# Reworked tail of the feed-forward output: last two weight slots taken tile by tile, last token tile normalised and stored in halves, output DMAs moved to the sync queue

A Trainium2 kernel in raw Bass, reviewed for correctness before it was run.

## The reference

~~~python
import jax, jax.numpy as jnp
from jax import lax
import numpy as np
D_MODEL = 1024
BATCH = 1
SEQ = 512
DEPTH = 1
HEAD_DIM = 64
NORM_EPS = 1e-6
RWKV_HEADS = 8
RWKV_WIDTH = RWKV_HEADS * HEAD_DIM
LORA_DECAY = 64
LORA_AAA = 64
LORA_GATE = 128
RWKV_COLS = 3 * RWKV_WIDTH + LORA_DECAY + LORA_AAA + LORA_GATE
RWKV_SPLITS = (RWKV_WIDTH, 2 * RWKV_WIDTH, 3 * RWKV_WIDTH,
               3 * RWKV_WIDTH + LORA_DECAY, 3 * RWKV_WIDTH + LORA_DECAY + LORA_AAA)
RWKV_GN_EPS = 64e-5
CONV_WIDTH = 512
CONV_K = 3
CONV_COLS = 3 * CONV_WIDTH
ATTN_GROUPS = ((128, 1), (512, 4), (2048, 16))
HEADS_PER_GROUP = 4
ATTN_HEADS = HEADS_PER_GROUP * len(ATTN_GROUPS)
ATTN_WIDTH = ATTN_HEADS * HEAD_DIM
ATTN_COLS = 3 * ATTN_WIDTH
ATTN_OUT_WIDTH = HEADS_PER_GROUP * HEAD_DIM
ALIBI_MAX_EXP = 8.0
N_BRANCH = 3
GATE_COLS = N_BRANCH * D_MODEL
IN_COLS = RWKV_COLS + CONV_COLS + ATTN_COLS + GATE_COLS
IN_SPLITS = (RWKV_COLS, RWKV_COLS + CONV_COLS, RWKV_COLS + CONV_COLS + ATTN_COLS)
BRANCH_ROWS = RWKV_WIDTH + CONV_WIDTH + ATTN_OUT_WIDTH
D_FF = ((8 * D_MODEL + 767) // 768) * 256
kernel_name = "hybrid_rwkv7_shortconv_dilatedattn_gated"
def rmsnorm(x, g):
    xf = x.astype(jnp.float32)
    y = xf * lax.rsqrt(jnp.mean(xf * xf, axis=-1, keepdims=True) + NORM_EPS)
    return (y * g.astype(jnp.float32)).astype(x.dtype)
def token_shift(t):
    return jnp.pad(t, ((0, 0), (1, 0), (0, 0)))[:, :-1]
def rwkv7_step(state, inp):
    r, w, k, v, a, b = inp
    sa = jnp.einsum('bhvk,bhk->bhv', state, a)
    state = state * w[:, :, None, :] + sa[..., None] * b[:, :, None, :] + v[..., None] * k[:, :, None, :]
    y = jnp.einsum('bhvk,bhk->bhv', state, r)
    return state, y
def rwkv7_time_mix(p, mu, w0, w_up, a0, a_up, g_up, k_k, k_a, r_k, ln_w, ln_b):
    bsz, seq, _ = p.shape
    xm = p + (token_shift(p) - p) * mu
    r, k, v, wl, al, gl = jnp.split(xm, RWKV_SPLITS, axis=-1)
    w_log = -jax.nn.softplus(-(w0 + jnp.tanh(wl) @ w_up)) - 0.5
    a = jax.nn.sigmoid(a0 + al @ a_up)
    g = jax.nn.sigmoid(gl) @ g_up
    def heads(t):
        return t.astype(jnp.float32).reshape(bsz, seq, RWKV_HEADS, HEAD_DIM)
    kk = heads(k * k_k)
    kk = kk * lax.rsqrt(jnp.maximum(jnp.sum(kk * kk, axis=-1, keepdims=True), 1e-12))
    k = k * (1 + (a - 1) * k_a)
    rh, kh, vh, ah = heads(r), heads(k), heads(v), heads(a)
    decay = jnp.exp(-jnp.exp(heads(w_log)))
    xs = tuple(jnp.moveaxis(t, 1, 0) for t in (rh, decay, kh, vh, -kk, kk * ah))
    state0 = jnp.zeros((bsz, RWKV_HEADS, HEAD_DIM, HEAD_DIM), jnp.float32)
    _, y = lax.scan(rwkv7_step, state0, xs)
    y = jnp.moveaxis(y, 0, 1)
    mean = jnp.mean(y, axis=-1, keepdims=True)
    var = jnp.mean(jnp.square(y - mean), axis=-1, keepdims=True)
    y = (y - mean) * lax.rsqrt(var + RWKV_GN_EPS)
    y = y * ln_w.astype(jnp.float32).reshape(RWKV_HEADS, HEAD_DIM) + ln_b.astype(jnp.float32).reshape(RWKV_HEADS, HEAD_DIM)
    y = y + jnp.sum(rh * kh * r_k.astype(jnp.float32), axis=-1, keepdims=True) * vh
    return (y.reshape(bsz, seq, RWKV_WIDTH) * g.astype(jnp.float32)).astype(p.dtype)
def short_conv_mix(p, conv_w):
    seq = p.shape[1]
    b_gate, c_gate, xc = jnp.split(p, 3, axis=-1)
    u = jnp.pad(c_gate * xc, ((0, 0), (CONV_K - 1, 0), (0, 0)))
    y = conv_w[0] * u[:, 0:seq] + conv_w[1] * u[:, 1:seq + 1] + conv_w[2] * u[:, 2:seq + 2]
    return b_gate * y
def alibi_slopes():
    return jnp.exp2(-ALIBI_MAX_EXP * jnp.arange(1, ATTN_HEADS + 1, dtype=jnp.float32) / ATTN_HEADS)
def dilated_window_group(q, k, v, slopes, window, dilation):
    bsz, seq, hg, e = q.shape
    blk = window // dilation
    sub_len = seq // dilation
    n_blk = -(-sub_len // blk)
    pad = n_blk * blk - sub_len
    def to_blocks(t):
        t = t.reshape(bsz, sub_len, dilation, hg, e).transpose(0, 2, 1, 3, 4)
        t = jnp.pad(t, ((0, 0), (0, 0), (0, pad), (0, 0), (0, 0)))
        return t.reshape(bsz, dilation, n_blk, blk, hg, e)
    def with_prev(t):
        prev = jnp.pad(t, ((0, 0), (0, 0), (1, 0), (0, 0), (0, 0), (0, 0)))[:, :, :-1]
        return jnp.concatenate([prev, t], axis=3)
    qb = to_blocks(q)
    kc = with_prev(to_blocks(k))
    vc = with_prev(to_blocks(v))
    s = jnp.einsum('bdnqhe,bdnkhe->bdnhqk', qb, kc) * (HEAD_DIM ** -0.5)
    steps = blk + jnp.arange(blk)[:, None] - jnp.arange(2 * blk)[None, :]
    in_window = (steps >= 0) & (steps <= blk)
    exists = (jnp.arange(n_blk)[:, None] > 0) | (jnp.arange(2 * blk)[None, :] >= blk)
    mask = in_window[None] & exists[:, None, :]
    alibi = -slopes[:, None, None] * (steps * dilation).astype(jnp.float32)[None]
    s = jnp.where(mask[None, None, :, None], s + alibi[None, None, None], -jnp.inf)
    m = jnp.max(s, axis=-1, keepdims=True)
    pexp = jnp.exp(s - m)
    l = jnp.sum(pexp, axis=-1, keepdims=True)
    o = jnp.einsum('bdnhqk,bdnkhe->bdnqhe', pexp / l, vc)
    lse = jnp.transpose((m + jnp.log(l))[..., 0], (0, 1, 2, 4, 3))
    def from_blocks(t):
        t = t.reshape((bsz, dilation, n_blk * blk) + t.shape[4:])[:, :, :sub_len]
        t = jnp.moveaxis(t, 1, 2)
        return t.reshape((bsz, seq) + t.shape[3:])
    return from_blocks(o), from_blocks(lse)
def dilated_attention_mix(p):
    bsz, seq, _ = p.shape
    q, k, v = (t.astype(jnp.float32).reshape(bsz, seq, ATTN_HEADS, HEAD_DIM) for t in jnp.split(p, 3, axis=-1))
    slopes = alibi_slopes()
    outs, lses = [], []
    for gi, (window, dilation) in enumerate(ATTN_GROUPS):
        sl = slice(gi * HEADS_PER_GROUP, (gi + 1) * HEADS_PER_GROUP)
        o, lse = dilated_window_group(q[:, :, sl], k[:, :, sl], v[:, :, sl], slopes[sl], window, dilation)
        outs.append(o)
        lses.append(lse)
    o = jnp.stack(outs)
    wts = jax.nn.softmax(jnp.stack(lses), axis=0)
    y = jnp.sum(wts[..., None] * o, axis=0)
    return y.reshape(bsz, seq, ATTN_OUT_WIDTH).astype(p.dtype)
def setup_inputs(seed: int = 0) -> dict:
    key = jax.random.key(seed)
    ks = jax.random.split(key, 32)
    f32 = jnp.float32
    def nrm(k, shape, scale):
        return jax.random.normal(k, shape, f32) * scale
    def gain(k, shape):
        return 1.0 + 0.05 * jax.random.normal(k, shape, f32)
    w_branch = jnp.concatenate([
        nrm(ks[20], (DEPTH, RWKV_WIDTH, D_MODEL), RWKV_WIDTH ** -0.5),
        nrm(ks[21], (DEPTH, CONV_WIDTH, D_MODEL), CONV_WIDTH ** -0.5),
        nrm(ks[22], (DEPTH, ATTN_OUT_WIDTH, D_MODEL), ATTN_OUT_WIDTH ** -0.5)], axis=1)
    return {
        "x": nrm(ks[0], (BATCH, SEQ, D_MODEL), 1.0),
        "norm_mix_pre": gain(ks[1], (DEPTH, D_MODEL)),
        "norm_mix_post": gain(ks[2], (DEPTH, D_MODEL)),
        "norm_ffn_pre": gain(ks[3], (DEPTH, D_MODEL)),
        "norm_ffn_post": gain(ks[4], (DEPTH, D_MODEL)),
        "w_in": nrm(ks[5], (DEPTH, D_MODEL, IN_COLS), D_MODEL ** -0.5),
        "rwkv_mu": jax.random.uniform(ks[6], (DEPTH, RWKV_COLS), f32),
        "rwkv_w0": jax.random.uniform(ks[7], (DEPTH, RWKV_WIDTH), f32, -6.0, 1.0),
        "rwkv_w_up": nrm(ks[8], (DEPTH, LORA_DECAY, RWKV_WIDTH), 0.5 * LORA_DECAY ** -0.5),
        "rwkv_a0": nrm(ks[9], (DEPTH, RWKV_WIDTH), 0.5),
        "rwkv_a_up": nrm(ks[10], (DEPTH, LORA_AAA, RWKV_WIDTH), 0.5 * LORA_AAA ** -0.5),
        "rwkv_g_up": nrm(ks[11], (DEPTH, LORA_GATE, RWKV_WIDTH), LORA_GATE ** -0.5),
        "rwkv_k_k": 0.85 + 0.05 * jax.random.normal(ks[12], (DEPTH, RWKV_WIDTH), f32),
        "rwkv_k_a": gain(ks[13], (DEPTH, RWKV_WIDTH)),
        "rwkv_r_k": nrm(ks[14], (DEPTH, RWKV_HEADS, HEAD_DIM), 0.1),
        "rwkv_ln_w": gain(ks[15], (DEPTH, RWKV_WIDTH)),
        "rwkv_ln_b": nrm(ks[16], (DEPTH, RWKV_WIDTH), 0.02),
        "conv_w": nrm(ks[17], (DEPTH, CONV_K, CONV_WIDTH), CONV_K ** -0.5),
        "w_branch": w_branch,
        "w_out": nrm(ks[23], (DEPTH, D_MODEL, D_MODEL), D_MODEL ** -0.5),
        "w_ffn_in": nrm(ks[24], (DEPTH, D_MODEL, 2 * D_FF), D_MODEL ** -0.5),
        "w_ffn_out": nrm(ks[25], (DEPTH, D_FF, D_MODEL), D_FF ** -0.5),
    }
def reference(x, norm_mix_pre, norm_mix_post, norm_ffn_pre, norm_ffn_post, w_in, rwkv_mu, rwkv_w0,
              rwkv_w_up, rwkv_a0, rwkv_a_up, rwkv_g_up, rwkv_k_k, rwkv_k_a, rwkv_r_k, rwkv_ln_w, rwkv_ln_b,
              conv_w, w_branch, w_out, w_ffn_in, w_ffn_out):
    for l in range(DEPTH):
        h = rmsnorm(x, norm_mix_pre[l])
        proj = h @ w_in[l]
        p_rwkv, p_conv, p_attn, p_gate = jnp.split(proj, IN_SPLITS, axis=-1)
        y_a = rwkv7_time_mix(p_rwkv, rwkv_mu[l], rwkv_w0[l], rwkv_w_up[l], rwkv_a0[l], rwkv_a_up[l],
                             rwkv_g_up[l], rwkv_k_k[l], rwkv_k_a[l], rwkv_r_k[l], rwkv_ln_w[l], rwkv_ln_b[l])
        y_b = short_conv_mix(p_conv, conv_w[l])
        y_c = dilated_attention_mix(p_attn)
        g_a, g_b, g_c = jnp.split(jax.nn.sigmoid(p_gate), N_BRANCH, axis=-1)
        wb = w_branch[l]
        merged = (g_a * (y_a @ wb[:RWKV_WIDTH])
                  + g_b * (y_b @ wb[RWKV_WIDTH:RWKV_WIDTH + CONV_WIDTH])
                  + g_c * (y_c @ wb[RWKV_WIDTH + CONV_WIDTH:]))
        x = x + rmsnorm(merged @ w_out[l], norm_mix_post[l])
        h = rmsnorm(x, norm_ffn_pre[l])
        gate, up = jnp.split(h @ w_ffn_in[l], 2, axis=-1)
        x = x + rmsnorm((jax.nn.silu(gate) * up) @ w_ffn_out[l], norm_ffn_post[l])
    return x
_drawn_inputs = setup_inputs
def setup_inputs(seed=0):
    import zlib
    import numpy as np
    out = dict(_drawn_inputs(seed))
    spreads = {}
    factors = {'rwkv_w_up': 6.137,
     'rwkv_k_k': 3.518,
     'rwkv_k_a': 2.676,
     'rwkv_ln_w': 2.98,
     'rwkv_ln_b': 8.0}
    for name, (base, spread) in spreads.items():
        noise = np.random.default_rng([zlib.crc32(name.encode()), seed]).standard_normal(out[name].shape)
        drawn = base * np.exp(spread * noise) if base else spread * noise
        out[name] = __import__('jax').numpy.asarray(drawn.astype(out[name].dtype))
    for name, factor in factors.items():
        out[name] = (out[name] * factor).astype(out[name].dtype)
    return out
~~~

## The kernel before

This version passed the check below.

Parts that the change does not touch are left out, as marked.

~~~python
import math
from contextlib import ExitStack
import concourse.bass as bass
from concourse import mybir
def hybrid_layer(nc, x, norm_mix_post, norm_ffn_pre, norm_ffn_post, w_in, rwkv_w_up, rwkv_a_up, rwkv_g_up,
                 rwkv_ln_w, rwkv_ln_b, w_branch, w_out, w_ffn_in, w_ffn_out, x_t, channel_params, out, spill):
    F = mybir.dt.float32
    R = mybir.dt.float32r
    I32 = mybir.dt.int32
    ALU = mybir.AluOpType
    ACT = mybir.ActivationFunctionType
    AX = mybir.AxisListType.X
    P = 128
    SEQ, D = x.shape[1], x.shape[2]
    NT = SEQ // P
    KT = D // P
    HD = 64
    RW = rwkv_ln_w.shape[1]
    NH = RW // HD
    NJ = RW // P
    CW = 512
    CJ = CW // P
    HG, NG, NK = 4, 3, 2
    DILATION = (1, 4, 16)
    AJ = HG * NG * HD // P
    WINDOW = 128
    STRIDE = 4
    FT = w_ffn_out.shape[1] // P
    DFF = FT * P
    RT = 3 * NJ + 2
    GATE0 = w_in.shape[2] - 3 * D
    PROJ_T = GATE0 // P
    CONV_T = 0
    ATT_T = RT + 3 * CJ
    SPILL_CONV, SPILL_ATT, SPILL_GATE = 0, 3 * CJ, PROJ_T - RT
    BT = 2 * NJ + 2
    NORM_EPS, GN_EPS = 1e-6, 64e-5
    DECAY = math.exp(-0.5)
    NEG = -3.0e38
    PAD = 2
    PITCH = SEQ + PAD
    LEVELS = 6
    SC = 256
    SLOT = KT * SC
    N_RWKV = RT * P // SC
    N_WIN = w_in.shape[2] // SC
    PER_T = 6
    LO_PARTS = 4
    S_REST = N_RWKV + NT * PER_T
    N_LEFT = N_WIN - S_REST
    N_MERGE, N_OUT, N_FIN, N_FOUT = D // SC, KT // 2, FT, FT // 2
    S_ATT = N_WIN + 1
    S_MERGE = [N_WIN] + [S_ATT + g for g in range(1, N_MERGE)]
    S_OUT = N_WIN + N_MERGE + 1
    S_FIN = S_OUT + N_OUT
    S_FOUT = S_FIN + N_FIN
    N_SLOTS = S_FOUT + N_FOUT
    C_MU = 0
    C_W0 = C_MU + RT
    C_A0 = C_W0 + NJ
    C_KK = C_A0 + NJ
    C_KA = C_KK + NJ
    C_RK = C_KA + NJ
    C_CONV = C_RK + NJ
    C_PRE = C_CONV + 3 * CJ
    C_FPRE = C_PRE + KT
    N_PARAMS = C_FPRE + KT
    N_UNSCALED = 5
    N_WARM = 10
    PIECES = [(0, 1), (1, 2), (2, 3), (3, 4), (4, 6), (6, KT)]
    C_OMKA = 64
    C_BLOCK = 62
    S_X, S_SIGMA, S_Z, S_EPS, S_SCRAP = 0, 8, 16, 60, 56
    with ExitStack() as ctx:
# ... lines 75 to 88 left out
        AT_RUN = top[0]
# ... lines 90 to 94 left out
        AT_LORA = top[0]
# ... lines 96 to 100 left out
        RESIDUE = (nc.sbuf_base + 127) // 128 * 128 % 512
        ARENA = top[0] + (RESIDUE - top[0]) % 512
# ... lines 103 to 108 left out
        AT_S = up32(RT * PITCH * 4)
        AT_C = up32((RT + CJ) * PITCH * 4)
        AT_Q = up32(ATT_T * PITCH * 4)
# ... lines 112 to 204 left out
        ps = ctx.enter_context(nc.psum_tensor("ps", [P, 8, SEQ], F))
        class Signal:
            def __init__(self, name, per=1):
                self.sem, self.per = ctx.enter_context(nc.semaphore(name)), per
            def at(self, turn=0, k=0):
                return turn * self.per + k + 1
        def sem(name):
            return ctx.enter_context(nc.semaphore(name))
# ... lines 213 to 251 left out
        toks_done, toks_ready, bonus_done = Signal("toks_done"), Signal("toks_ready"), Signal("bonus_done")
        mt_done, mt_ready = Signal("mt_done", NH // 2), Signal("mt_ready", NH // 2)
        pairs_ready, halves_ready = Signal("pairs_ready"), Signal("halves_ready")
        excess_done, excess_turned = Signal("excess_done", LEVELS - 1), Signal("excess_turned", LEVELS - 2)
        cross_done, cross_ready = Signal("cross_done"), Signal("cross_ready")
        w_done, w_ready = Signal("w_done"), Signal("w_ready")
        x_done, x_ready = Signal("x_done", 2), Signal("x_ready", 2)
        u_done, u_ready = Signal("u_done", 2), Signal("u_ready", 2)
        s_done, s_ready = Signal("s_done", 2), Signal("s_ready", 2)
        y_done = Signal("y_done", 2)
        y_mid, y_sq, y_var = Signal("y_mid"), Signal("y_sq"), Signal("y_var")
        y_std, y_ready, y_turned, y_a_ready = Signal("y_std"), Signal("y_ready"), Signal("y_turned"), Signal("y_a_ready")
        state_zero = sem("state_zero")
        y_hi_ready, y_lo_ready = sem("y_hi_ready"), sem("y_lo_ready")
        att_tile_done = sem("att_tile_done")
        att_merged, pair_merged, merged_ready = sem("att_merged"), sem("pair_merged"), sem("merged_ready")
        branch_read = sem("branch_read")
        z_tile_done, z_root, x1_ready = sem("z_tile_done"), sem("z_root"), sem("x1_ready")
        f_gate_ready, f_read = sem("f_gate_ready"), sem("f_read")
        silu_sig, f_act_ready, f_hi_ready, f_lo_ready = sem("silu_sig"), sem("f_act_ready"), sem("f_hi_ready"), sem("f_lo_ready")
        row_ready = sem("row_ready")
        SPILLED = [16 * sum(1 for n in range(N_RWKV, N_WIN) if (n - N_RWKV) % 2 == b) for b in range(2)]
        block = ctx.enter_context(nc.Block())
        def cols(j0, n=1, lo=PAD, width=SEQ):
            return proj[:, j0:j0 + n, lo:lo + width]
        def head_of(gi, hh, which):
            rows, j = slice(HD * (hh % 2), HD * (hh % 2) + HD), hh // 2
            return proj[rows, ATT_T + which * AJ + 2 * gi + j, PAD:PAD + SEQ]
        def sort_tokens(ap):
            return ap.rearrange("p (i r) -> p r i", r=STRIDE)
        def unsort(ap):
            return ap.rearrange("p (r i) -> p i r", r=STRIDE)
        def token_blocks(ap):
            return ap.rearrange("p (i r) -> p i r", r=STRIDE)
        def lo_of(n, q=LO_PARTS - 1):
            return n * LO_PARTS + (q + 1)
        def over(ap, shape):
            return ap.unsqueeze(2).broadcast_to(shape)
        TILES = [((i + NH // 2 * half) % NH, half) for i in range(NH) for half in range(2)]
        FOUR_TILES = [(i + NH // 2 * a, half) for i in range(NH // 2) for half in range(2) for a in range(2)]
        lands = lambda h, half: half if h < NH // 2 else 1 - half
        LANDED = [(0, slice(0, NH // 2), slice(0, P), slice(0, P))] + [
            (1, slice(NH // 2, NH), slice(HD * p, HD * p + HD), slice(HD - HD * p, P - HD * p)) for p in range(2)]
        MT_PAIRS = [(0, 2), (1, 3), (4, 6), (5, 7)]
        mt_bank = lambda h: (1, 2, 3, 1)[[h in pair for pair in MT_PAIRS].index(True)]
        at = lambda h, c: c if h < NH // 2 else 1 - c
        y_bank = lambda h, b: 2 + 2 * b + h % 2
        both_banks = lambda b: slice(2 + 2 * b, 4 + 2 * b)
        HEADS = [h for pair in zip(range(NH // 2), range(NH // 2, NH)) for h in pair]
        own = [slice(HD * c, HD * c + HD) for c in range(2)]
        other = [own[1], own[0]]
        by_bank = lambda t: t.rearrange("p (a h) c -> p a h c", a=2)
        first_half = [lambda t, b=1 << l: t.rearrange("p h (n two b) -> p h n two b", two=2, b=b)[:, :, :, 0, :]
                      for l in range(LEVELS)]
        QUARTER = P // 4
        N_PAIRS = NK * HG // 2
        N_HEADS = NK * HG
        LEFT_BANK = [6] + [7] * (2 * N_LEFT - 2) + [6]
# ... lines 310 to 327 left out
        SUMS = NK * NT * HG
# ... lines 329 to 355 left out
        def _(sp):
# ... lines 357 to 383 left out
            FIRST_LATE = S_REST - 3
# ... lines 385 to 432 left out
            for m in range(N_OUT):
                par.b = (S_OUT + m) % 2
                load(S_OUT + m, [(half2(par.b), wo[m])])
                if m == 0:
                    sp.wait_ge(slot_used, S_ATT + 1)
                    sp.dma_start(x_in[:], x[0].rearrange("(t p) d -> p t d", p=P)).then_inc(xin_loaded, 16)
                    sp.dma_start(gain_mix[:], norm_mix_post.broadcast_to((P, D))).then_inc(gains_loaded, 16)
                if m == 1:
                    sp.wait_ge(slot_used, S_OUT)
                    sp.wait_ge(pair_merged, N_MERGE)
                    sp.dma_start(gain_pre[:], norm_ffn_pre.broadcast_to((P, D))).then_inc(gains_loaded, 16)
            sp.dma_start(gain_ffn[:], norm_ffn_post.broadcast_to((P, D))).then_inc(gain_ffn_loaded, 16)
            wf2 = w_ffn_in[0].rearrange("(k p) (half n two c) -> n two half p k c", p=P, c=P, half=2, two=2)
            with sp.Fori(0, N_FIN // 2, 1) as i:
                for b in range(2):
                    par.b = (S_FIN + b) % 2
                    dst = w_raw[:, par.b].rearrange("p (k half c) -> p k half c", k=KT, half=2)
                    load(i * 2 + (S_FIN + b), [(dst[:, :, 0], wf2[i, b, 0]), (dst[:, :, 1], wf2[i, b, 1])])
            for m in range(N_FOUT):
                par.b = (S_FOUT + m) % 2
                load(S_FOUT + m, [(half2(par.b), wd[m])])
            sp.wait_ge(out_stored, 16 * NT)
        def raw_value(n, i=None, stride=2):
            extra = sum(1 for m in range(S_FIN, min(n + 1, S_FOUT)) if m % 2 == n % 2)
            value = 16 * (n // 2 + n % 2 + extra)
            if i is None:
                return value
            return i * (stride // 2 * (32 if n >= S_FIN else 16)) + value
        @block.gpsimd
        def _(pool):
            g = nc.gpsimd
            ch = Chain(pool, pool_chain)
            link = ch.link
            def low(n, b):
                pool.wait_ge(hi_ready, n + 1)
                for q in range(LO_PARTS):
                    c = slice(q * SLOT // LO_PARTS, (q + 1) * SLOT // LO_PARTS)
                    g.tensor_tensor(w_lo[:, b, c], w_raw[:, b, c], w_hi[:, b, c].bitcast(F), ALU.subtract).then_inc(lo_ready, 1)
            for i, (k0, k1) in enumerate(PIECES):
                c = slice(k0 * SC, k1 * SC)
                if k1 < KT:
                    pool.wait_ge(piece_hi_ready, i + 1)
                else:
                    pool.wait_ge(hi_ready, 1)
                g.tensor_tensor(w_lo[:, 0, c], w_raw[:, 0, c], w_hi[:, 0, c].bitcast(F),
                                ALU.subtract).then_inc(piece_lo_ready if k1 < KT else lo_ready, 1 if k1 < KT else LO_PARTS)
            link(g.memset(ident[:], 0.0))
# ... lines 480 to 547 left out
        def _(act):
# ... lines 549 to 551 left out
            def high(n, loaded, b):
                act.wait_ge(raw_loaded[b], loaded)
                if not (isinstance(n, int) and n < 2):
                    act.wait_ge(slot_used, n - 1)
                s.copy(w_hi[:, b], w_raw[:, b]).then_inc(hi_ready, 1)
            def root_mean_square(src, junk, c, root, squared, n, done):
                s.activation(junk, src, ACT.Square, accum_out=stat[:, c:c + 1]).then_inc(squared, 1)
                act.wait_ge(squared, n)
                s.activation(stat[:, root:root + 1], stat[:, c:c + 1], ACT.Sqrt, bias=stat[:, S_EPS:S_EPS + 1],
                             scale=1.0 / D).then_inc(done, 1)
            def z_root_of(t, turn, slots):
                if t < NT - 1:
                    act.wait_ge(z_tile_done, turn * (NT - 1) + t + 1)
                else:
                    act.wait_ge(slot_used, slots)
                root_mean_square(z_of(t), squares[:], S_Z + t, (S_SIGMA, S_Z)[turn] + t, z_squared, turn * NT + t + 1, z_root)
            def x1_root_of(t):
# ... lines 569 to 577 left out
            for i, (k0, k1) in enumerate(PIECES):
                act.wait_ge(piece_loaded[i], 32)
                c = slice(k0 * SC, k1 * SC)
                s.copy(w_hi[:, 0, c], w_raw[:, 0, c]).then_inc(piece_hi_ready if k1 < KT else hi_ready, 1)
                for k in range(k0, k1):
                    s.activation(b_hi[:, k], x_ct[:, k], ACT.Copy,
                                 scale=params[:, C_PRE + k:C_PRE + k + 1]).then_inc(b_hi_ready, 1)
                act.wait_ge(second_loaded[i], 16)
                s.copy(w_hi[:, 1, c], w_raw[:, 1, c]).then_inc(second_hi_ready if k1 < KT else hi_ready, 1)
            for k in range(KT):
                if k >= 3:
                    act.wait_ge(sq_added, k - 2)
                s.activation(sq_x[:, k % 2] if k else sq_sum[:], x_ct[:, k], ACT.Square).then_inc(sq_made, 1)
            high(2, raw_value(2), 0)
            s.activation(stat[:, S_SCRAP:S_SCRAP + 1], stat[:, S_EPS:S_EPS + 1], ACT.Sqrt)
            act.wait_ge(sum_done, 1)
            s.activation(rstd_x[:], ps[:, 6], ACT.Sqrt, bias=stat[:, S_EPS:S_EPS + 1], scale=1.0 / D).then_inc(root_x_ready, 1)
            high(3, raw_value(3), 1)
            for i in range(NT):
# ... lines 597 to 603 left out
            def rwkv(T):
# ... lines 605 to 609 left out
                def evacuate(q):
# ... lines 611 to 616 left out
                    else:
                        act.wait_ge(slot_used, T * PER_T + (N_RWKV + k + 1))
                    tile = T * 2 * PER_T + q - 3 * CJ
                    if 0 <= tile < 3 * AJ and tile % AJ >= 2:
# ... lines 621 to 635 left out
                need(kk_ready)
                s.activation(sq[:], kk[:], ACT.Square).then_inc(sq_ready.sem, 1)
                need(z_ready)
                s.activation(sig[:], sig[:], ACT.Sigmoid).then_inc(sig_ready.sem, 1)
# ... lines 640 to 645 left out
                need(ssq_ready)
                s.activation(sq[:], sq[:], ACT.Sqrt).then_inc(norm_ready.sem, 1)
                if T > 0:
                    next_high(T - 1, PER_T - 1)
# ... lines 650 to 652 left out
                s.activation(prev[:], prev[:], ACT.Exp, scale=-DECAY)
                s.activation(cum[:], cum[:], ACT.Exp, scale=DECAY).then_inc(exps_ready.sem, 1)
                for q in (1, 2, 3):
                    evacuate(q)
# ... lines 657 to 690 left out
                need(y_mid)
                s.activation(y2[:], y1[:], ACT.Square).then_inc(y_sq.sem, 1)
                need(y_var)
                s.activation(small[:, 48:48 + NH], small[:, 48:48 + NH], ACT.Sqrt).then_inc(y_std.sem, 1)
                if T < NT - 1:
                    lora_inputs(T + 1)
# ... lines 697 to 714 left out
            def keep(i):
# ... lines 716 to 720 left out
                else:
                    act.wait_ge(slot_used, n + 1)
                s.copy(spill_buf[:, b, half], ps[:, LEFT_BANK[i]]).then_inc(spill_copied, 1)
                if half == 1:
# ... lines 725 to 800 left out
            for m in range(N_OUT - 2):
                high(S_OUT + m + 2, raw_value(S_OUT + m + 2), (S_OUT + m) % 2)
            z_root_of(0, 0, S_FIN)
            z_root_of(1, 0, S_FIN)
            high_turned(0)
            high(S_FIN, raw_value(S_FIN), S_FIN % 2)
            high_turned(1)
            z_root_of(2, 0, S_FIN)
            z_root_of(3, 0, S_FIN)
            high_turned(2)
            high(S_FIN + 1, raw_value(S_FIN + 1), (S_FIN + 1) % 2)
            high_turned(3)
            for t in range(NT):
                x1_root_of(t)
            def ffn_in(i):
                for b in range(2):
                    n = i * 2 + b
                    act.wait_ge(f_gate_ready, n + 1)
                    s.activation(f_sig[:], f_gate[:], ACT.Sigmoid).then_inc(silu_sig, 1)
                    high(n + S_FIN + 2, raw_value(S_FIN + 2 + b, i) if not isinstance(i, int) else raw_value(S_FIN + 2 + b + 2 * i),
                         (S_FIN + b) % 2)
            def f_high(m):
                act.wait_ge(f_act_ready, 2 * m + 2)
                if m >= 2:
                    act.wait_ge(slot_used, S_FOUT + m - 1)
                s.copy(f_hi[:, m % 2], f_all[:, 2 * m:2 * m + 2]).then_inc(f_hi_ready, 1)
            with act.Fori(0, N_FIN // 2 - 1, 1) as i:
                ffn_in(i)
            f_high(0)
            f_high(1)
            ffn_in(N_FIN // 2 - 1)
            for m in range(2, N_FOUT):
                high(S_FOUT + m, raw_value(S_FOUT + m), (S_FOUT + m) % 2)
                f_high(m)
            for t in range(NT + 1):
                if t < NT:
                    z_root_of(t, 1, N_SLOTS)
                if t > 0:
                    act.wait_ge(row_ready, t)
                    act.dma_start(out[0].rearrange("(t p) d -> t p d", p=P)[t - 1], x1[:, t - 1]).then_inc(out_stored, 16)
        @block.vector
        def _(dve):
            v = nc.vector
            ch = Chain(dve, dve_chain)
            link = ch.link
            def add_normed(t, xin, gain, dst, done):
                dve.wait_ge(z_root, NT + t + 1)
                link(v.reciprocal(stat[:, S_Z + t:S_Z + t + 1], stat[:, S_Z + t:S_Z + t + 1]))
                link(v.scalar_tensor_tensor(out=row[:], in0=z_of(t), scalar=stat[:, S_Z + t:S_Z + t + 1], in1=gain[:],
                                            op0=ALU.mult, op1=ALU.mult))
                v.tensor_tensor(dst[:, t], xin[:, t], row[:], ALU.add).then_inc(done, 1)
            v.memset(stat[:, S_EPS:S_EPS + 1], NORM_EPS).then_inc(eps_ready, 1)
            v.memset(all_ones[:], 1.0).then_inc(ones_ready, 1)
            dve.wait_ge(params_loaded, 16)
            link(v.tensor_scalar(params[:, C_OMKA:C_OMKA + NJ], params[:, C_KA:C_KA + NJ], -1.0, 1.0, ALU.mult, ALU.add))
            pre = [params[:, C_PRE + k:C_PRE + k + 1] for k in range(KT)]
            for k in range(KT):
                dve.wait_ge(b_hi_ready, k + 1)
                v.scalar_tensor_tensor(out=b_lo[:, k], in0=x_ct[:, k], scalar=pre[k], in1=b_hi[:, k].bitcast(F),
                                       op0=ALU.mult, op1=ALU.subtract).then_inc(b_lo_ready, 1)
                for i, (k0, k1) in enumerate(PIECES):
                    if k == k1 - 1:
# ... lines 863 to 865 left out
                        else:
                            dve.wait_ge(hi_ready, 2)
                            dve.wait_ge(lo_ready, lo_of(0))
                        v.tensor_tensor(w_lo[:, 1, c], w_raw[:, 1, c], w_hi[:, 1, c].bitcast(F),
                                        ALU.subtract).then_inc(second_lo_ready if k1 < KT else lo_ready, 1 if k1 < KT else LO_PARTS)
            link(v.memset(proj[:, 0:RT, 0:PAD], 0.0))
            for k in range(1, KT):
                dve.wait_ge(sq_made, k + 1)
                if k >= 2:
                    dve.wait_ge(sq_added, k - 1)
                v.tensor_tensor(sq_sum[:], sq_sum[:], sq_x[:, k % 2], ALU.add).then_inc(sq_added, 1)
            dve.wait_ge(root_x_ready, 1)
            v.reciprocal(rstd_x[:], rstd_x[:]).then_inc(rstd_x_ready, 1)
            dve.wait_ge(rstd_x_ready, 1)
            def unscaled_out(n):
                dve.wait_ge(slot_used, n + 1)
                bank = 2 * (n % 3)
                v.tensor_tensor(cols(2 * n, 2), ps[:, bank:bank + 2], rstd_x[:].unsqueeze(1).broadcast_to((P, 2, SEQ)),
# ... lines 884 to 888 left out
            MIXED_AFTER = {N_RWKV - 3: (0, 2 * NJ), N_RWKV - 2: (2 * NJ, 3 * NJ), N_RWKV - 1: (3 * NJ, RT)}
# ... lines 890 to 945 left out
            for n in range(2, N_RWKV):
                if n < N_UNSCALED:
                    unscaled_out(n)
                else:
                    dve.wait_ge(slot_used, n + 1)
                    v.tensor_copy(cols(2 * n, 2), ps[:, 2 * (n % 3):2 * (n % 3) + 2]).then_inc(proj_out, 1)
                if n < N_RWKV - 3:
# ... lines 953 to 989 left out
            def rwkv(T):
# ... lines 991 to 1057 left out
                v.tensor_tensor(first(0), first(0), qb[:].rearrange("p h (n b) -> p (h n) b", b=1),
                                ALU.add).then_inc(pairs_ready.sem, 1)
                need(excess_done, 0)
                for a, hs, to, landed in LANDED:
# ... lines 1062 to 1120 left out
                link(v.tensor_reduce(small[:, 48:48 + NH], y2[:], AX, ALU.add))
                v.tensor_scalar(small[:, 48:48 + NH], small[:, 48:48 + NH], 1.0 / HD, GN_EPS, ALU.mult, ALU.add).then_inc(y_var.sem, 1)
                for c in range(2):
                    r = own[c]
# ... lines 1125 to 1208 left out
            for j in range(2):
# ... lines 1210 to 1212 left out
                link(v.tensor_tensor(term, o_dil[:, j], ps[:, NK * j + 1], ALU.mult))
                v.tensor_tensor(y_c[:, j], y_c[:, j], term, ALU.add).then_inc(y_c_ready, 1)
            dve.wait_ge(y_c_ready, 2)
            low_parts(2 * NJ, BT)
            for k in range(KT):
# ... lines 1218 to 1220 left out
                else:
                    dve.wait_ge(slot_used, S_ATT + 1)
                v.tensor_tensor(merged[:, k], ps[:, k % 4], g_att[:, k], ALU.mult).then_inc(att_merged, 1)
            dve.wait_ge(att_merged, KT)
            for g in range(N_MERGE):
                dve.wait_ge(slot_used, S_MERGE[g] + 1)
                dve.wait_ge(g_ab_ready, g + 1)
                pair = merged[:, 2 * g:2 * g + 2]
# ... lines 1229 to 1248 left out
            def z_with_gains(t):
                dve.wait_ge(z_squared, t + 1)
                link(v.tensor_tensor(z_gained[:, t % 2], z_of(t), gain_both[:], ALU.mult))
            def widened(t):
                dve.wait_ge(z_root, t + 1)
                for half in range(2):
                    c = slice(half * SEQ, (half + 1) * SEQ)
                    v.scalar_tensor_tensor(out=x1_wide[:, t, c], in0=x_gained[:, t, c], scalar=sigma(t), in1=z_gained[:, t % 2, c],
                                           op0=ALU.mult, op1=ALU.add).then_inc(wide_ready, 1)
            def low_turned(t):
                for half in range(2):
# ... lines 1260 to 1265 left out
            def x1_of(t):
                link(v.reciprocal(z_rstd(t), sigma(t)))
                v.scalar_tensor_tensor(out=x1[:, t], in0=x1[:, t], scalar=z_rstd(t), in1=x_in[:, t],
                                       op0=ALU.mult, op1=ALU.add).then_inc(x1_ready, 1)
            z_with_gains(0)
            z_to_x1(0)
# ... lines 1272 to 1289 left out
            for t in range(NT):
                dve.wait_ge(x1_root, t + 1)
                link(v.tensor_tensor(x_root(t), x_root(t), sigma(t), ALU.mult))
                link(v.reciprocal(x_root(t), x_root(t)))
                v.tensor_scalar(row_diag[:, t], ident[:], x_root(t), None, ALU.mult).then_inc(diag_ready, 1)
            dve.wait_ge(rows_spread, 1)
            link(v.tensor_copy(row_scale[:], ps[:, 4]))
            def ffn_in(i):
                for b in range(2):
                    n = i * 2 + b
                    bank = (S_FIN + b) % 2 * 2
                    dve.wait_ge(slot_used, n + S_FIN + 1)
                    v.tensor_tensor(f_gate[:], ps[:, bank], row_scale[:], ALU.mult).then_inc(f_gate_ready, 1)
                    v.tensor_tensor(f_up[:], ps[:, bank + 1], row_scale[:], ALU.mult).then_inc(f_read, 1)
                    dve.wait_ge(f_read, n + 1)
                    link(v.tensor_tensor(f_up[:], f_up[:], f_gate[:], ALU.mult))
                    dve.wait_ge(silu_sig, n + 1)
                    by_pair = f_all[:].rearrange("p (n two) t -> p n two t", two=2)
                    v.tensor_tensor(by_pair[:, i, b], f_up[:], f_sig[:], ALU.mult).then_inc(f_act_ready, 1)
                    dve.wait_ge(f_act_ready, n + 1)
            def f_low(m):
                dve.wait_ge(f_hi_ready, m + 1)
                v.tensor_tensor(f_lo[:, m % 2], f_all[:, 2 * m:2 * m + 2], f_hi[:, m % 2].bitcast(F),
                                ALU.subtract).then_inc(f_lo_ready, 1)
            ch.loop(2)
            with dve.Fori(0, N_FIN // 2 - 1, 1) as i:
                ch.begin(i)
                ffn_in(i)
            ch.begin(N_FIN // 2 - 1)
            f_low(0)
            f_low(1)
            ffn_in(N_FIN // 2 - 1)
            ch.end(N_FIN // 2)
            for m in range(2, N_FOUT):
                f_low(m)
            dve.wait_ge(gain_ffn_loaded, 16)
            for t in range(NT):
                add_normed(t, x1, gain_ffn, x1, row_ready)
        @block.tensor
        def _(pe):
            t_ = nc.tensor
            def three(dst, w0, w1, a0, a1, first, last):
                t_.matmul(dst, w0, a0, start=first, stop=False)
                t_.matmul(dst, w0, a1, start=False, stop=False)
                return t_.matmul(dst, w1, a0, start=False, stop=last)
            def part_ready(n, q):
                pe.wait_ge(lo_ready, lo_of(n, q))
            def by_channel(n, b, bank, ahi, alo, col_tiles=(0, 1)):
                wh = w_hi[:, b].rearrange("p (k c) -> p k c", k=KT)
                wl = w_lo[:, b].rearrange("p (k c) -> p k c", k=KT)
                for m in col_tiles:
                    c = slice(m * P, (m + 1) * P)
                    for k in range(KT):
                        if m == 0 and k % 2 == 0:
                            part_ready(n, k // 2)
                        last = three(ps[:, bank + m], wh[:, k, c], wl[:, k, c], ahi[:, k], alo[:, k], k == 0, k == KT - 1)
                return last
            def by_token(n, b, ahi, alo, first, final, t, ks=(0, 1), ready=False):
                wh = w_hi[:, b].rearrange("p (k c) -> p k c", k=2)
                wl = w_lo[:, b].rearrange("p (k c) -> p k c", k=2)
                s_ = slice(t * P, (t + 1) * P)
                for k in ks:
                    for half in range(2):
                        if not ready:
                            part_ready(n, 2 * k + half)
                        c = slice(half * SEQ, (half + 1) * SEQ)
                        last = three(ps[:, 2 * t + half], ahi(k)[:, s_], alo(k)[:, s_], wh[:, k, c], wl[:, k, c],
                                     first and k == 0, final and k == 1)
                return last
            def turn_wide(t):
# ... lines 1360 to 1377 left out
            TOGETHER = 4
            for i, (k0, k1) in enumerate(PIECES):
# ... lines 1380 to 1386 left out
                if i < TOGETHER:
                    pe.wait_ge(second_lo_ready, i + 1)
                    first_slots(1, range(k0, k1), range(2))
            last.then_inc(slot_used, 1)
            late = range(PIECES[TOGETHER][0], KT)
            pe.wait_ge(lo_ready, lo_of(1))
            first_slots(1, late, range(2)).then_inc(slot_used, 1)
            pe.wait_ge(sq_added, KT - 1)
            t_.matmul(ps[:, 6], all_ones[:], sq_sum[:], start=True, stop=True).then_inc(sum_done, 1)
            for n in range(2, N_RWKV):
# ... lines 1397 to 1400 left out
                ahi, alo = (b_hi, b_lo) if n < N_UNSCALED else (a_hi, a_lo)
                by_channel(n, n % 2, 2 * (n % 3), ahi, alo).then_inc(slot_used, 1)
            pe.wait_ge(consts_ready, 1)
            pe.wait_ge(ups_loaded, 48)
            def rwkv(T):
# ... lines 1406 to 1413 left out
                def fill_steps(count):
                    for _ in range(count):
# ... lines 1416 to 1427 left out
                        if kt == KT - 1 and step == 2:
                            last.then_inc(slot_used if half else first_tile, 1)
                def fill(count):
                    fill_steps(3 * count)
# ... lines 1432 to 1561 left out
            def fill_left(count):
                for _ in range(count):
# ... lines 1564 to 1578 left out
                    if kt == KT - 1 and step == 2:
                        last.then_inc(slot_used if half else first_tile, 1)
            def turn_values(t0, bank):
                for t in range(t0, t0 + 2):
# ... lines 1583 to 1684 left out
            MERGE = [(br, m, k) for br in range(2) for m in range(2) for k in range(NJ)]
# ... lines 1686 to 1689 left out
            for j in range(2):
# ... lines 1691 to 1694 left out
                last.then_inc(spread, 1)
            merge(0, MERGE[4:]).then_inc(slot_used, 1)
            b = S_ATT % 2
            wh = w_hi[:, b].rearrange("p (k c) -> p k c", k=2)
            wl = w_lo[:, b].rearrange("p (k c) -> p k c", k=2)
            pe.wait_ge(y_lo_ready, BT)
            for m in range(KT):
# ... lines 1702 to 1704 left out
                for k in range(2):
                    if m % 4 == 0:
                        part_ready(S_ATT, 2 * k + m // 4)
                    last = three(ps[:, m % 4], wh[:, k, c], wl[:, k, c], y_hi(2 * NJ + k), y_lo(2 * NJ + k), k == 0, k == 1)
                last.then_inc(att_tile_done if m < KT - 1 else slot_used, 1)
            for g in range(1, N_MERGE):
                merge(g, MERGE).then_inc(slot_used, 1)
            def out_unit(m, t, ks=(0, 1)):
                return by_token(S_OUT + m, (S_OUT + m) % 2, lambda k: a_hi[:, 2 * m + k], lambda k: a_lo[:, 2 * m + k],
                                m == 0, m == N_OUT - 1, t, ks, ready=t != (2 if m == 0 else 0))
            for m in range(N_OUT - 2):
                pe.wait_ge(a_lo_ready, NT + m + 1)
                for t in (2, 3, 0, 1) if m == 0 else range(NT):
                    if m == 0:
                        pe.wait_ge(branch_read, 2 * (N_MERGE - 2) + (t + 2) % NT + 1)
                    last = out_unit(m, t)
                last.then_inc(slot_used, 1)
            m = N_OUT - 1
            pe.wait_ge(a_lo_ready, NT + m)
            out_unit(m - 1, 0)
            out_unit(m - 1, 1)
            pe.wait_ge(a_lo_ready, NT + m + 1)
            out_unit(m, 0).then_inc(z_tile_done, 1)
            out_unit(m - 1, 2)
            out_unit(m, 1).then_inc(z_tile_done, 1)
            turn_wide(0)
            out_unit(m - 1, 3).then_inc(slot_used, 1)
            out_unit(m, 2, (0,))
            turn_wide(1)
            out_unit(m, 2, (1,)).then_inc(z_tile_done, 1)
            out_unit(m, 3).then_inc(slot_used, 1)
            def first_ffn(tokens, col, ks):
                b = S_FIN % 2
# ... lines 1738 to 1740 left out
                for k in ks:
                    if tokens.start == 0 and col == 0 and k % 2 == 0:
                        part_ready(S_FIN, k // 2)
                    last = three(ps[:, 2 * b + col, tokens], wh[:, k, c], wl[:, k, c], a_hi[:, k, tokens], a_lo[:, k, tokens],
                                 k == 0, k == KT - 1)
                return last
# ... lines 1747 to 1753 left out
            first_ffn(early, 1, range(4, KT))
            pe.wait_ge(h_lo_ready, 2 * NT)
            first_ffn(late, 0, range(KT))
            first_ffn(late, 1, range(KT)).then_inc(slot_used, 1)
            n, par = S_FIN + 1, (S_FIN + 1) % 2
            by_channel(n, par, 2 * par, a_hi, a_lo, (0,))
            pe.wait_ge(diag_ready, NT)
            for t in range(NT):
                last = t_.matmul(ps[:, 4, t * P:(t + 1) * P], row_ones, row_diag[:, t], start=True, stop=True)
            last.then_inc(rows_spread, 1)
            by_channel(n, par, 2 * par, a_hi, a_lo, (1,)).then_inc(slot_used, 1)
            def ffn_in(i):
                for b in range(2):
                    n = i * 2 + b
                    pe.wait_ge(f_read, n - 1)
                    par = (S_FIN + b) % 2
                    by_channel(n + S_FIN, par, 2 * par, a_hi, a_lo).then_inc(slot_used, 1)
            with pe.Fori(1, N_FIN // 2, 1) as i:
                ffn_in(i)
            pe.wait_ge(f_read, N_FIN - 1)
            last_pair = (S_FOUT - 1) % 2
            for m in range(N_FOUT):
                pe.wait_ge(f_lo_ready, m + 1)
                for i, t in enumerate((2, 3, 1 - last_pair, last_pair) if m == 0 else range(NT)):
                    if m == 0 and t == last_pair:
                        pe.wait_ge(f_read, N_FIN)
                    last = by_token(S_FOUT + m, (S_FOUT + m) % 2, lambda k: f_hi[:, m % 2, k], lambda k: f_lo[:, m % 2, k],
                                    m == 0, m == N_FOUT - 1, t, ready=i > 0)
                    if m == N_FOUT - 1 and t < NT - 1:
                        last.then_inc(z_tile_done, 1)
                last.then_inc(slot_used, 1)
_INS = ["x", "norm_mix_post", "norm_ffn_pre", "norm_ffn_post", "w_in", "rwkv_w_up", "rwkv_a_up", "rwkv_g_up", "rwkv_ln_w", "rwkv_ln_b",
        "w_branch", "w_out", "w_ffn_in", "w_ffn_out", "x_t", "channel_params"]
_PARAMS = ["rwkv_mu", "rwkv_w0", "rwkv_a0", "rwkv_k_k", "rwkv_k_a", "rwkv_r_k", "conv_w", "norm_mix_pre", "norm_ffn_pre"]
def kernel(**inputs):
    import numpy as _np
    import concourse.bacc as _bacc
    from concourse.bass_utils import run_bass_kernel_spmd as _run
    nc = _bacc.Bacc("TRN2", target_bir_lowering=False, num_devices=1)
    laid = dict(inputs)
    laid["x_t"] = _np.asarray(inputs["x"])[0].T
    laid["channel_params"] = _np.concatenate([_np.asarray(inputs[n]).reshape(-1, 128) for n in _PARAMS]).T
    arrays, args = {}, []
    for name in _INS:
        a = _np.ascontiguousarray(laid[name])
        arrays[name] = a
        args.append(nc.dram_tensor(name, a.shape, mybir.dt.from_np(a.dtype), kind="ExternalInput").ap())
    shape = inputs["x"].shape
    args.append(nc.dram_tensor("out", shape, mybir.dt.float32, kind="ExternalOutput").ap())
    args.append(nc.dram_tensor("spill", ((inputs["w_in"].shape[2] - inputs["rwkv_mu"].shape[1]) // 128, 128, shape[1]), mybir.dt.float32, kind="Internal").ap())
    hybrid_layer(nc, *args)
    r = _run(nc, [arrays], core_ids=[0])
    return r.results[0]["out"]
~~~

## The change

The change shortens the end of the kernel. The last two feed-forward output slots are multiplied tile by tile, so that tiles 0 to 2 finish early and their normalisation and stores overlap the remaining matmuls. The last tile is finished one 512-column half at a time: ScalarE sums the squares of each half while VectorE multiplies that half by the gain, and the first half's mean square plus epsilon is passed as the bias of the final square root. The stores move to the sync engine, the last tile goes out in two halves, and the Sqrt table is loaded ahead of need.

~~~diff
--- before.py
+++ after.py
@@ -269,8 +269,9 @@
         z_tile_done, z_root, x1_ready = sem("z_tile_done"), sem("z_root"), sem("x1_ready")
         f_gate_ready, f_read = sem("f_gate_ready"), sem("f_read")
         silu_sig, f_act_ready, f_hi_ready, f_lo_ready = sem("silu_sig"), sem("f_act_ready"), sem("f_hi_ready"), sem("f_lo_ready")
         row_ready = sem("row_ready")
+        bias_ready = sem("bias_ready")
         SPILLED = [16 * sum(1 for n in range(N_RWKV, N_WIN) if (n - N_RWKV) % 2 == b) for b in range(2)]
         block = ctx.enter_context(nc.Block())
         def cols(j0, n=1, lo=PAD, width=SEQ):
             return proj[:, j0:j0 + n, lo:lo + width]
@@ -450,9 +451,17 @@
                     load(i * 2 + (S_FIN + b), [(dst[:, :, 0], wf2[i, b, 0]), (dst[:, :, 1], wf2[i, b, 1])])
             for m in range(N_FOUT):
                 par.b = (S_FOUT + m) % 2
                 load(S_FOUT + m, [(half2(par.b), wd[m])])
-            sp.wait_ge(out_stored, 16 * NT)
+            ot = out[0].rearrange("(t p) d -> t p d", p=P)
+            for t in range(NT - 1):
+                sp.wait_ge(row_ready, t + 1)
+                sp.dma_start(ot[t], x1[:, t]).then_inc(out_stored, 16)
+            for half in range(2):
+                c = slice(half * SEQ, (half + 1) * SEQ)
+                sp.wait_ge(row_ready, NT + half)
+                sp.dma_start(ot[NT - 1][:, c], x1[:, NT - 1, c]).then_inc(out_stored, 16)
+            sp.wait_ge(out_stored, 16 * (NT + 1))
         def raw_value(n, i=None, stride=2):
             extra = sum(1 for m in range(S_FIN, min(n + 1, S_FOUT)) if m % 2 == n % 2)
             value = 16 * (n // 2 + n % 2 + extra)
             if i is None:
@@ -831,14 +840,24 @@
             ffn_in(N_FIN // 2 - 1)
             for m in range(2, N_FOUT):
                 high(S_FOUT + m, raw_value(S_FOUT + m), (S_FOUT + m) % 2)
                 f_high(m)
-            for t in range(NT + 1):
-                if t < NT:
-                    z_root_of(t, 1, N_SLOTS)
-                if t > 0:
-                    act.wait_ge(row_ready, t)
-                    act.dma_start(out[0].rearrange("(t p) d -> t p d", p=P)[t - 1], x1[:, t - 1]).then_inc(out_stored, 16)
+            s.activation(stat[:, S_SCRAP:S_SCRAP + 1], stat[:, S_EPS:S_EPS + 1], ACT.Sqrt)
+            for t in range(NT - 1):
+                z_root_of(t, 1, N_SLOTS)
+            last = NT - 1
+            for half in range(2):
+                c = slice(half * SEQ, (half + 1) * SEQ)
+                if half == 0:
+                    act.wait_ge(z_tile_done, 2 * (NT - 1) + 1)
+                else:
+                    act.wait_ge(slot_used, N_SLOTS)
+                s.activation(squares[:, c], z_of(last)[:, c], ACT.Square,
+                             accum_out=stat[:, S_Z + last + half:S_Z + last + half + 1]).then_inc(z_squared, 1)
+            act.wait_ge(z_squared, 2 * NT + 1)
+            act.wait_ge(bias_ready, 1)
+            s.activation(stat[:, S_Z + last:S_Z + last + 1], stat[:, S_Z + last + 1:S_Z + last + 2], ACT.Sqrt,
+                         bias=stat[:, S_Z + last + 2:S_Z + last + 3], scale=1.0 / D).then_inc(z_root, 1)
         @block.vector
         def _(dve):
             v = nc.vector
             ch = Chain(dve, dve_chain)
@@ -1322,10 +1341,29 @@
             ch.end(N_FIN // 2)
             for m in range(2, N_FOUT):
                 f_low(m)
             dve.wait_ge(gain_ffn_loaded, 16)
-            for t in range(NT):
+            for t in range(NT - 1):
                 add_normed(t, x1, gain_ffn, x1, row_ready)
+            last = NT - 1
+            rstd = stat[:, S_Z + last:S_Z + last + 1]
+            for half in range(2):
+                c = slice(half * SEQ, (half + 1) * SEQ)
+                if half == 0:
+                    dve.wait_ge(z_tile_done, 2 * (NT - 1) + 1)
+                else:
+                    dve.wait_ge(slot_used, N_SLOTS)
+                link(v.tensor_tensor(row[:, c], z_of(last)[:, c], gain_ffn[:, c], ALU.mult))
+                if half == 0:
+                    dve.wait_ge(z_squared, 2 * NT)
+                    v.tensor_scalar(stat[:, S_Z + last + 2:S_Z + last + 3], rstd, 1.0 / D, NORM_EPS,
+                                    ALU.mult, ALU.add).then_inc(bias_ready, 1)
+            dve.wait_ge(z_root, 2 * NT)
+            link(v.reciprocal(rstd, rstd))
+            for half in range(2):
+                c = slice(half * SEQ, (half + 1) * SEQ)
+                v.scalar_tensor_tensor(out=x1[:, last, c], in0=row[:, c], scalar=rstd, in1=x1[:, last, c],
+                                       op0=ALU.mult, op1=ALU.add).then_inc(row_ready, 1)
         @block.tensor
         def _(pe):
             t_ = nc.tensor
             def three(dst, w0, w1, a0, a1, first, last):
@@ -1771,18 +1809,38 @@
             with pe.Fori(1, N_FIN // 2, 1) as i:
                 ffn_in(i)
             pe.wait_ge(f_read, N_FIN - 1)
             last_pair = (S_FOUT - 1) % 2
-            for m in range(N_FOUT):
+            def ffn_out(m, t, ready):
+                return by_token(S_FOUT + m, (S_FOUT + m) % 2, lambda k: f_hi[:, m % 2, k], lambda k: f_lo[:, m % 2, k],
+                                m == 0, m == N_FOUT - 1, t, ready=ready)
+            for m in range(N_FOUT - 2):
                 pe.wait_ge(f_lo_ready, m + 1)
                 for i, t in enumerate((2, 3, 1 - last_pair, last_pair) if m == 0 else range(NT)):
                     if m == 0 and t == last_pair:
                         pe.wait_ge(f_read, N_FIN)
-                    last = by_token(S_FOUT + m, (S_FOUT + m) % 2, lambda k: f_hi[:, m % 2, k], lambda k: f_lo[:, m % 2, k],
-                                    m == 0, m == N_FOUT - 1, t, ready=i > 0)
-                    if m == N_FOUT - 1 and t < NT - 1:
-                        last.then_inc(z_tile_done, 1)
+                    last = ffn_out(m, t, i > 0)
                 last.then_inc(slot_used, 1)
+            for t in range(NT - 1):
+                for m in range(N_FOUT - 2, N_FOUT):
+                    if t == 0:
+                        pe.wait_ge(f_lo_ready, m + 1)
+                    last = ffn_out(m, t, t > 0)
+                last.then_inc(z_tile_done, 1)
+            t = NT - 1
+            s_ = slice(t * P, (t + 1) * P)
+            for half in range(2):
+                c = slice(half * SEQ, (half + 1) * SEQ)
+                for m in range(N_FOUT - 2, N_FOUT):
+                    b = (S_FOUT + m) % 2
+                    wh = w_hi[:, b].rearrange("p (k c) -> p k c", k=2)
+                    wl = w_lo[:, b].rearrange("p (k c) -> p k c", k=2)
+                    for k in range(2):
+                        last = three(ps[:, 2 * t + half], f_hi[:, m % 2][:, k, s_], f_lo[:, m % 2][:, k, s_], wh[:, k, c], wl[:, k, c],
+                                     False, m == N_FOUT - 1 and k == 1)
+                if half == 0:
+                    last.then_inc(z_tile_done, 1)
+            last.then_inc(slot_used, 2)
 _INS = ["x", "norm_mix_post", "norm_ffn_pre", "norm_ffn_post", "w_in", "rwkv_w_up", "rwkv_a_up", "rwkv_g_up", "rwkv_ln_w", "rwkv_ln_b",
         "w_branch", "w_out", "w_ffn_in", "w_ffn_out", "x_t", "channel_params"]
 _PARAMS = ["rwkv_mu", "rwkv_w0", "rwkv_a0", "rwkv_k_k", "rwkv_k_a", "rwkv_r_k", "conv_w", "norm_mix_pre", "norm_ffn_pre"]
 def kernel(**inputs):
~~~

## The check

The check is the build for the chip, then a run in the instruction-level simulator with its race detector on. The run must end, and the outputs must be finite and agree with the reference within bounds. The ways it can end:

A. it passes
B. a data race: two accesses to the same memory (SBUF, PSUM or DRAM) that nothing orders, a PSUM bank conflict among them
C. a semaphore race: a wait that different increments can meet, or an increment or clear that is not ordered with a wait and can change what the wait sees
D. deadlock or hang: instructions wait on each other for ever, whether the build finds the cycle, the simulator stops, or the run times out
E. NaN or inf turns up in an output or on the way
F. wrong values: finite, but they differ from the reference by more than the check allows
G. a read of memory that was never written or still holds another tile's data, or an access out of bounds
H. the build refuses the kernel: no space, an operand or instruction that the hardware rules do not allow, or a check of the builder such as low-precision accumulation
I. the chip stops the program with an error

## The review, before the run

Sizes: NT=4, N_FOUT=11, S_FOUT=65, N_SLOTS=76. Last-tile columns 0–511 are PSUM bank 6 and columns 512–1023 are bank 7.

**Semaphore counts.**
- `slot_used`: the loop over `range(N_FOUT - 2)` brings it to 74, and `last.then_inc(slot_used, 2)` brings it to 76. The highest earlier requirement is in `high(75)` and `f_high(10)`, which need 74. No cycle.
- `z_tile_done`: 3 from the first turn, 3 from tiles 0–2, then 7 at half 0. The waits use `2 * (NT - 1) + 1` = 7. Correct.
- `z_squared`: 4 + 3 + 2 = 9. VectorE waits for 8 and ScalarE for 9. Correct.
- `z_root`: 4 + 3 + 1 = 8, matching `2 * NT`.
- `row_ready`: 3 + 2 = 5; SP waits 1, 2, 3, 4, 5.
- `out_stored`: 5 × 16 = 80 = `16 * (NT + 1)`.

**Matmul operands.** At t=0 the PE still waits `f_lo_ready` 10 and 11, and weight parts for both slots since `ready` is False. Later tiles reuse them safely. Slots 74 and 75 sit in different halves of `w_hi`, `w_lo`, `f_hi` and `f_lo`, and nothing overwrites them. Each bank still sees start only at m=0. The hand-written last tile uses the same slices as `by_token`.

**Statistics columns.** Column 19 holds half 0's sum, 20 half 1's, and 21 the bias. VectorE reads 19 after `z_squared` 8. ScalarE overwrites 19 only after `bias_ready`. The root is sqrt(sum1/D + sum0/D + eps), which is correct. ScalarE waits for its own sums before reading them.

**Stores.** Each DMA follows its `row_ready`. Half 0's DMA and VectorE's half 1 write touch disjoint columns.

**PSUM readers of the last tile.** This is the weak place. ScalarE waits `z_tile_done` 7 and then runs `s.activation(squares[:, c], z_of(last)[:, c], ACT.Square, ...)`. VectorE waits for the same value and runs `link(v.tensor_tensor(row[:, c], z_of(last)[:, c], gain_ffn[:, c], ALU.mult))`. Both read all 128 partitions of bank 6, and neither waits for the other first.

For bank 7 both wait on `slot_used >= N_SLOTS`. VectorE's `z_squared` 8 wait orders only ScalarE's half 0, and it comes after VectorE's own half 0 read. ScalarE's `bias_ready` wait comes after both squares.

Timing makes bank 7 the likelier overlap. Even if VectorE reaches half 0 late because of `add_normed(2)`, both engines can be parked on `slot_used` 76 and start together, each streaming 512 elements.

The Trainium skill's PSUM page says two engines may not access one bank and quadrant at once, and that a ScalarE read against a VectorE read raises the collision error too. Two reads are therefore not harmless here.

The old code kept the two apart. `add_normed` read `z_of(t)` only after `z_root`, and `z_with_gains` waits `z_squared` before its read. The new tail drops that order. A wait on `z_squared` 8 before VectorE's half 0 product and on 9 before half 1's would restore it.

**The `row` buffer.** `add_normed(2)` ends with an unlinked add that reads `row`. The next VectorE instruction writes `row[:, 0:512]` after waiting only on the PE. In the old loop `link(v.reciprocal(...))` stood between them. In-order streaming probably makes this safe, but a strict checker could object.

**Rest.** `tensor_tensor` has one PSUM input, as allowed. Increments above 1 already occur (`LO_PARTS`). One more semaphore should fit. The scratch Sqrt writes a column nobody visible reads. Splitting the sum of squares changes only rounding.

The least trusted place is the pair of unordered bank 6 and bank 7 reads. The remaining doubt is whether the simulator's detector counts two reads as a bank conflict.

Chances: A 0.25, B 0.66, C 0.02, D 0.02, E 0.005, F 0.015, G 0.01, H 0.015, I 0.005.

Forecast: B

## The result

The version failed with a data race.

~~~text
PsumBankConflict: PSUM bank conflict (core 0): DVE READ(ps) and the earlier Activation READ(ps) both use PSUM bank 6, partitions 0-31, and nothing orders them: the earlier instruction is Activation instruction #454 and engine DVE is only synchronized with Activation instructions through #453. Two engines may not access one 2048-byte PSUM bank within the same 32-partition quadrant at the same time, reads included and whether or not their bytes overlap (here partitions 0-127 on Activation and 0-127 on DVE): the bank is one single-ported RAM per partition and the hardware does not arbitrate. On trn2 the NEFF runs to completion and NRT reports TRAINIUM_NC_ERROR_TYPE_PSUM_COLLISION (NRT_EXEC_COMPLETED_WITH_ERR, code 1004), a colliding read can return corrupted data and a colliding Activation or DVE write is mostly dropped; measured for every pairing of a PE write, an Activation read or write and a DVE read or write in one block, clean across quadrants and across banks. Order the two with a semaphore wait, or put them on different banks. (neuron-cc's scheduler fences such pairs, in a pass concourse does not run; Tile serializes the accesses to each PSUM bank.)
Prior Instruction I-1356 : ACT Activation wait:S[z_tile_done]>=7 out=[dt.float32@squares_143_set:[[1024, 128], [1, 512]], dt.float32@stat_64_set+19:[[64, 128], [1, 1]]] in=[dt.float32@ps_set+3072:[[4096, 128], [1, 512]], 0, 1, 0] func=ActivationFunctionType.Square  update:S[z_squared]++1
Current Instruction I-2540 : DVE TensorTensor wait:S[z_tile_done]>=7 out=[dt.float32@row_144_set:[[1024, 128], [1, 512]]] in=[dt.float32@ps_set+3072:[[4096, 128], [1, 512]], dt.float32@gain_ffn_141_set:[[1024, 128], [1, 512]]] op=AluOpType.mult  update:S[dve_chain]++1
~~~

## The repair

A later version passed the same check. Against the failing version:

~~~diff
--- before.py
+++ after.py
@@ -1340,27 +1340,24 @@
             ffn_in(N_FIN // 2 - 1)
             ch.end(N_FIN // 2)
             for m in range(2, N_FOUT):
                 f_low(m)
             dve.wait_ge(gain_ffn_loaded, 16)
             for t in range(NT - 1):
                 add_normed(t, x1, gain_ffn, x1, row_ready)
             last = NT - 1
             rstd = stat[:, S_Z + last:S_Z + last + 1]
+            dve.wait_ge(row_ready, NT - 1)
             for half in range(2):
                 c = slice(half * SEQ, (half + 1) * SEQ)
-                if half == 0:
-                    dve.wait_ge(z_tile_done, 2 * (NT - 1) + 1)
-                else:
-                    dve.wait_ge(slot_used, N_SLOTS)
+                dve.wait_ge(z_squared, 2 * NT + half)
                 link(v.tensor_tensor(row[:, c], z_of(last)[:, c], gain_ffn[:, c], ALU.mult))
                 if half == 0:
-                    dve.wait_ge(z_squared, 2 * NT)
                     v.tensor_scalar(stat[:, S_Z + last + 2:S_Z + last + 3], rstd, 1.0 / D, NORM_EPS,
                                     ALU.mult, ALU.add).then_inc(bias_ready, 1)
             dve.wait_ge(z_root, 2 * NT)
             link(v.reciprocal(rstd, rstd))
             for half in range(2):
                 c = slice(half * SEQ, (half + 1) * SEQ)
                 v.scalar_tensor_tensor(out=x1[:, last, c], in0=row[:, c], scalar=rstd, in1=x1[:, last, c],
                                        op0=ALU.mult, op1=ALU.add).then_inc(row_ready, 1)
         @block.tensor
~~~

## Why

**The two reads.** In the failing version the last token tile, t = 3, occupies PSUM banks 6 and 7. Both ScalarE and VectorE read each half of it directly.

ScalarE runs `act.wait_ge(z_tile_done, 2 * (NT - 1) + 1)` and then `s.activation(squares[:, c], z_of(last)[:, c], ACT.Square, ...)`. VectorE runs `dve.wait_ge(z_tile_done, 2 * (NT - 1) + 1)` and then `link(v.tensor_tensor(row[:, c], z_of(last)[:, c], gain_ffn[:, c], ALU.mult))`.

The count is 7 in both: three increments in the first turn, three from tiles 0 to 2, and one after half 0 of the last tile. That wait orders each reader after the PE's matmuls into bank 6. It does not order the two readers against each other.

**How the message follows.** Both printed instructions carry `wait:S[z_tile_done]>=7` and the input `ps_set+3072`. With 512 columns per bank, 3072 / 512 = 6, so both read bank 6 on all 128 partitions. The accumulator at `stat_64_set+19` is column S_Z + 3 = 19, which identifies the half 0 Square.

The tool says VectorE is synchronized with Activation only through #453, and the Square is #454. This fits the code. VectorE's last wait on ScalarE before the product is the `z_root` wait in `add_normed(2)`, for NT + 2 + 1 = 7. The ScalarE instruction that raises `z_root` to 7 is the square root of tile 2, which directly precedes the half 0 Square in ScalarE's code. That #453 is that square root is inferred from this order.

VectorE does wait for `z_squared` 8, but the line comes after its half 0 product, so it is one instruction too late. Half 1 has the same defect on bank 7: both engines wait for `slot_used` at `N_SLOTS`. The run stopped at bank 6, so a report for bank 7 was not run.

The old tail was ordered because `add_normed` reads `z_of(t)` only after `z_root`, which ScalarE raises after its Square.

**The repair.** The curing line is `dve.wait_ge(z_squared, 2 * NT + half)`, placed before the product. ScalarE's half 0 Square raises `z_squared` to 8 and its half 1 Square raises it to 9, so each VectorE read now follows the ScalarE read of the same bank.

Removing the waits on `z_tile_done` and `slot_used` loses nothing, because ScalarE raised `z_squared` only after those same waits. Removing the later `dve.wait_ge(z_squared, 2 * NT)` is also safe, since the same value is now reached before the `tensor_scalar` that reads column 19. No cycle arises: ScalarE waits for `bias_ready` only after both Squares. This is a real ordering and so a cure, at the price of running the product after the Square on each half.

**The other added line.** `dve.wait_ge(row_ready, NT - 1)` waits for VectorE's own third add, in `add_normed(2)`. That orders the add's read of `row` before the new write of `row`. It adds no order with ScalarE, so it does not remove this report.

Whether the check would reject the repaired code without that line is not run. The evidence does not settle whether it was needed.

The changes on the sync queue, on ScalarE and on the PE all stand unchanged in the passing version.

## On a chip

It can do harm on a chip. The Trainium skill's PSUM page reports that a ScalarE read overlapping a VectorE read of one bank and quadrant raised the collision error on every measured execute and mostly gave the colliding readers wrong data, and the tool message says that reads are included and that a colliding read can return corrupted data. Whether these two reads overlap in time in a given run depends on timing that nothing shown measures.

## The review in hindsight

The review was right in cause and letter. The deciding step was to put the two readers side by side: "Both read all 128 partitions of bank 6, and neither waits for the other first." It then placed VectorE's wait on `z_squared` correctly, noting that `z_squared` 8 "comes after VectorE's own half 0 read". It took from the PSUM page that two reads collide on the chip, and left open whether the simulator's detector counts them; the run shows that it does.

The repair it proposed, `z_squared` 8 before half 0 and 9 before half 1, is the one in the passing version.

Its remark that bank 7 is "the likelier overlap" concerns timing on a chip. The tool reported bank 6 because it tests for missing order and bank 6 comes first in the code. Its doubt about `row` is not settled by the run; the passing version adds a wait there, but no run shows that it was required.

## What to carry to other kernels

When a tail is reworked so that two engines consume a matmul result at the same time, list every reader of each PSUM bank and find the wait that orders each pair. A shared wait on the producer orders neither reader against the other, and the Trainium skill's PSUM page counts read against read as a collision. Check the position of a wait as well as its value: a correct count placed after the read protects only what follows it.
